# A change to a kernel

A Trainium2 kernel in raw Bass. Each change is traced through the code before it is run; then its result is given, and at the end why.

## The inputs

From the reference program:

~~~python
D_MODEL = 1024
BATCH = 1
SEQ = 256
DEPTH = 2
GRID_W = 64
HEAD_DIM = 128
ATTN_WIDTH = D_MODEL
N_HEADS = ATTN_WIDTH // HEAD_DIM
N_KV_HEADS = 2
GROUP = N_HEADS // N_KV_HEADS
KV_WIDTH = N_KV_HEADS * HEAD_DIM
Q_BLOCK = 128
ROPE_THETA = 10000.0
ROPE_HALF = HEAD_DIM // 2
POOL_WINDOWS = (2, 4, 8, 16)
N_POOL_GROUPS = 4
POOL_WIDTH = D_MODEL // 2
POOL_GROUP_DIM = POOL_WIDTH // N_POOL_GROUPS
IN_COLS = ATTN_WIDTH + 2 * KV_WIDTH + POOL_WIDTH + 2 * D_MODEL
N_PEER_HEADS = 8
PEER_QUERY_DIM = 512
SUBKEY_DIM = PEER_QUERY_DIM // 2
N_KEYS = 128
N_EXPERTS = N_KEYS * N_KEYS
PEER_TOPK = 16
TOKEN_BLOCK = 128
N_ADA = 6
EPS = 1e-6
DEPTH_2 = 4
N_MIXERS = 3
HEAD_DIM_2 = 64
ROT_DIM = HEAD_DIM_2 // 4
ROPE_THETA_2 = 500000.0
NORM_EPS = 1e-6
D_FF = 4 * D_MODEL
DIFF_HEADS = D_MODEL // (2 * HEAD_DIM_2)
DIFF_QK_WIDTH = DIFF_HEADS * 2 * HEAD_DIM_2
DIFF_V_DIM = 2 * HEAD_DIM_2
DIFF_IN = 2 * DIFF_QK_WIDTH + DIFF_HEADS * DIFF_V_DIM
DENSE_Q_BLOCK = 128
MOBA_TOPK = 3
def setup_inputs(seed=0):
    out = dict(first_inputs(seed))
    for name, value in second_inputs(seed + 1).items():
        if name != "x":
            out[name + "_2"] = value
    return out
def setup_inputs(seed=0):
    import zlib
    import numpy as np
    out = dict(_drawn_inputs(seed))
    spreads = {}
    factors = {'q_norm_w': 8.0,
     'k_norm_w': 8.0,
     'pool_scale': 2.972,
     'mlp_norm_g_2': 3.204,
     'diff_lam_q2_2': 4.059,
     'diff_subln_g_2': 3.852,
     'swa_b_in_2': 25.668,
     'swa_sinks_2': 18.377,
     'final_norm_g_2': 7.86}
    for name, (base, spread) in spreads.items():
        noise = np.random.default_rng([zlib.crc32(name.encode()), seed]).standard_normal(out[name].shape)
        drawn = base * np.exp(spread * noise) if base else spread * noise
        out[name] = __import__('jax').numpy.asarray(drawn.astype(out[name].dtype))
    for name, factor in factors.items():
        out[name] = (out[name] * factor).astype(out[name].dtype)
    return out
~~~

## The kernel

This version passes the check below. Parts that the changes do not touch are left out, as marked.

~~~python
from contextlib import ExitStack
import concourse.bass as bass
import numpy as np
from concourse import mybir
F32 = mybir.dt.float32
F32R = mybir.dt.float32r
I32 = mybir.dt.int32
U32 = mybir.dt.uint32
ALU = mybir.AluOpType
ACT = mybir.ActivationFunctionType
AX = mybir.AxisListType.X
P = 128
D = 1024
S = 256
NT = S // P
KC = D // P
UC = 512
RING = 4
# ... lines 19 to 41 left out
IN_UNITS = [(n * UC, UC) for n in range(6)]
# ... lines 43 to 112 left out
class Counts:
    def __init__(self, ring=RING):
        self.ring = ring
        self.unit = 0
        self.lin = 0
# ... lines 118 to 125 left out
        self.slot = [0] * ring
    def next_slot(self):
        s = self.unit % self.ring
# ... lines 129 to 147 left out
NCH = len(CHUNKS)
# ... lines 149 to 159 left out
INS1 = ["x", "c", "ada_w", "ada_b", "norm_mix_w", "w_in", "q_norm_w", "k_norm_w", "w_attn_o",
# ... lines 161 to 166 left out
def program(nc, T, out):
    with ExitStack() as ctx:
        def sb(name, shape, dt=F32):
            return ctx.enter_context(nc.sbuf_tensor(name, shape, dt))
        def sem(name):
            return ctx.enter_context(nc.semaphore(name))
# ... lines 173 to 187 left out
        ring = sb("ring", [P, RING, KC, UC])
# ... lines 189 to 194 left out
        cact = sb("cact", [P, KC])
# ... lines 196 to 198 left out
        sm = sb("sm", [P, 2, NT, S])
        pr = sb("pr", [P, 2, NT, S])
        pT = sb("pT", [P, 2, NT, S])
# ... lines 202 to 223 left out
        lin = ctx.enter_context(nc.psum_tensor("lin", [P, 4, 512], F32))
        psT = ctx.enter_context(nc.psum_tensor("psT", [P, 2, 512], F32))
        psS = ctx.enter_context(nc.psum_tensor("psS", [P, 2, 512], F32))
# ... lines 227 to 229 left out
        mT = pT[:, :, :, :].rearrange("p a b s -> p (a b) s")
        mixT = xn[:, 0, :].rearrange("p (g s) -> p g s", s=S)
        qTx = sm[:, :, :, :].rearrange("p a b s -> p (a b) s")
        skT = [pT[:, 0, :, :].rearrange("p a (b k) -> p (a b) k", k=NKEY),
# ... lines 234 to 236 left out
        skn = ring[:, 2, 0:2, :].rearrange("p j (q d) -> p j q d", q=2)
# ... lines 238 to 241 left out
        small = pT[:, 1, :, :].rearrange("p a s -> p (a s)")
# ... lines 243 to 245 left out
        ring3 = ring[:, 3, :, :].rearrange("p k n -> p (k n)")
        ring2 = ring[:, 2, 2:8, :].rearrange("p k n -> p (k n)")
        pr1 = pr[:, :, :, :].rearrange("p a b s -> p (a b s)")
        sm1 = sm[:, 1, :, :].rearrange("p t s -> p (t s)")
# ... lines 250 to 253 left out
        one_col = tops[:, 0, 0:1]
# ... lines 255 to 258 left out
        def tr_bank(b):
            return (psT, psS)[b // 4 % 2][:, b // 2 % 2, :]
        def gqa_bank(b):
            return {8: psT[:, 0, :], 0: psT[:, 1, :], 2: psT[:, 0, :], 4: psT[:, 1, :], 6: psS[:, 1, :]}[b]
        def swa_bank(b):
            return {8: psS[:, 1, :], 0: psT[:, 0, :], 2: psT[:, 1, :], 4: lin[:, 2, :], 6: lin[:, 3, :]}[b]
# ... lines 265 to 273 left out
        def query_slot(h):
            return (h - 1) % 2
        def query_weights(h):
            return ring[:, query_slot(h), :, :] if h else query0
        def idx_at(cb):
            return psS[:, 0, 32 * (cb % 2):32 * (cb % 2) + TOPK]
        def w_at(cb):
            return psS[:, 0, 32 * (cb % 2) + 16:32 * (cb % 2) + 32]
        mixw = sm[:, 0, :, :].rearrange("p t s -> p (t s)").rearrange("p (g n) -> p g n", g=NPG)
        ones = prow[:, :]
        late_at = [proj[:, b % 2, (b // 2) * 2 * UC:(b // 2 + 1) * 2 * UC].rearrange("p (k n) -> p k n", n=UC) for b in range(4)]
        late_at += [cst("pool")[:, b * 2 * UC:(b + 1) * 2 * UC].rearrange("p (k n) -> p k n", n=UC) for b in range(2)]
        mix_sums = modc[:, 0:4 * NMIX]
        mix_acc = [cst("causal"), cst("band"), pr[:, 0, :, :].rearrange("p a b -> p (a b)"), rope_t[:, :, :].rearrange("p a n -> p (a n)")[:, UC:2 * UC]]
        ada_acc = rope_t[:, :, :].rearrange("p (a b) n -> p a (b n)", a=2)
        sc2 = xn[:, :, :].rearrange("p t (b n) -> p (t b) n", n=256)
        bias_row = vbuf[:, 0:2, :].rearrange("p a d -> p (a d)")
        def split_tensor(name, shape, at):
            return nc.alloc_sbuf_tensor_at(name, shape, F32R, offset=at)
        ws = split_tensor("weights_split", [P, NPC, 2, D], ring_at + 2 * 4 * KC * UC)
        xh = split_tensor("xT_high", [P, KC, S], xT_at)
        xl = split_tensor("xT_low", [P, KC, S], vbuf_at + 2 * 4 * D)
        xl1 = split_tensor("first_xT_low", [P, KC, S], tokb_at)
        a_s = split_tensor("act_split", [P, 2, 2, 4 * S], proj_at)
        def raw_unit(slot):
            if slot < 2:
                return ring[:, slot, :, :].rearrange("p k n -> p (k n)")
            return vbuf[:, 4 * slot - 8:4 * slot - 4, :].rearrange("p b d -> p (b d)")
        def xT_full(g):
            buf = (pr, pT)[g // 2][:, :, :, :].rearrange("p a b s -> p (a b) s")
            return buf[:, 2 * (g % 2):2 * (g % 2) + 2, :]
        def square_scrap(i):
            if i < 8:
                return xn[:, 1, i * P:(i + 1) * P]
            return pr1[:, (i - 8) * P:(i - 7) * P] if i < 16 else sm1[:, (i - 16) * P:(i - 15) * P]
        def rl(b):
            return proj[:, 1, b * 1024:(b + 1) * 1024]
        def raw_piece(slot, p, kind, w):
            if kind == "block":
                return ring[:, slot, :, p * P:(p + 1) * P]
            return ring[:, slot, :, :].rearrange("p k n -> p (k n)")[:, p * w:(p + 1) * w]
        def part(p, which, kind, w):
            a = ws[:, p, which, 0:w]
            return a.rearrange("p (k n) -> p k n", k=KC) if kind == "block" else a
        s_const = sem("const_loaded")
        s_tables = sem("tables_loaded")
        s_c = sem("c_loaded")
        s_wide = sem("wide_params_loaded")
# ... lines 322 to 327 stand in the diff
        mix_done = sem("next_mix_sum_done")
        gates_read = sem("second_gate_rows_read")
        q0_ld = sem("first_query_weights_loaded")
        q_ld = [sem(f"query_slot_loaded{i}") for i in range(2)]
        s_pool = sem("pool_windows_loaded_again")
        s_masks = sem("masks_loaded")
        s_par = sem("params_loaded")
        s_poolw = sem("pool_weights_loaded")
        ld = [sem(f"ring_slot_loaded{i}") for i in range(RING)]
        x_ready = sem("x_ready")
        n_sq = sem("norm_squares")
        n_rec = sem("norm_reciprocal")
        n_rstd = sem("norm_rstd")
        xn_ready = sem("xn_ready")
        tr_done = sem("transposed")
        tr_used = sem("transposes_copied")
        lin_done = sem("linear_done")
        lin_used = sem("linear_copied")
        p_tr = sem("params_transposed")
        p_col = sem("params_in_columns")
        s_cact = sem("c_activated")
        s_ada = sem("ada_done")
        acc_ready = sem("ada_partial_sums_ready")
        qk_ready = sem("qk_ready")
        hn_sq = sem("head_norm_mean_ready")
        hn_rs = sem("head_norm_rstd_ready")
        sc_done = sem("scores_done")
        sc_used = sem("scores_copied")
        sm_max = sem("score_max_ready")
        ex_done = sem("exp_done")
        pn_done = sem("probs_ready")
        pt_copied = sem("probs_transposed_copied")
        pt_done = sem("probs_transposed")
        pv_done = sem("heads_done")
        pv_used = sem("heads_copied")
        pl_mm = sem("pool_matmuls")
        pl_cp = sem("pool_copied")
        tok_ready = sem("attention_rows_ready")
        merged_ready = sem("merged_ready")
        x0_ready = sem("first_tile_x_ready")
        rec0_ready = sem("first_tile_reciprocal")
        rstd0_ready = sem("first_tile_rstd")
        ps0_done = sem("first_tile_scores_done")
        ps0_used = sem("first_tile_scores_copied")
        sk_ld = [sem(f"sub_keys_loaded{i}") for i in range(2)]
        sk_done = sem("sub_keys_transposed")
        sk_used = sem("sub_keys_copied")
        q_done = sem("peer_query_done")
# ... lines 376 to 443 left out
        def _(sp):
            def unit(u, src, *free):
                slot, _ = UNIT_AT[u]
                if free:
                    sp.wait_ge(*free)
                    if free[0] is lo_ready:
                        sp.wait_ge(lo3_ready, free[1] // 3)
                sp.dma_start((raw_unit(slot) if u[0] == "in" or u in FIRST_ADA else ring[:, slot, :, :].rearrange("p k n -> p (k n)"))
                             .rearrange("p (k n) -> p k n", k=KC), src).then_inc(ld[slot], 16)
            def cols_of(w, lo, n):
                return w.rearrange("(k p) n -> p k n", p=P)[:, :, lo:lo + n]
            sp.dma_start(cact[:, :], T["c"].rearrange("a (k p) -> p (a k)", p=P)).then_inc(s_c, 16)
            def params(l):
                sp.dma_start(prow[0:48, :], T["ada_b"][l].rearrange("(r j) -> r j", j=P)).then_inc(s_par, 16)
                sp.dma_start(prow[48:56, :], T["norm_mix_w"][l].rearrange("(r j) -> r j", j=P)).then_inc(s_par, 16)
                sp.dma_start(prow[56:64, :], T["norm_ffn_w"][l].rearrange("(r j) -> r j", j=P)).then_inc(s_par, 16)
                sp.dma_start(prow[64:72, :], T["c"].rearrange("a (r j) -> (a r) j", j=P)).then_inc(s_par, 16)
                sp.dma_start(prow[72:76, :], T["pool_scale"][l].rearrange("(r j) -> r j", j=P)).then_inc(s_par, 16)
            for n in range(NMIX):
                sp.dma_start(ring[:, n, :, :], cols_of(T["ada_w"][0], n * UC, UC)).then_inc(pre_ld[n], 16)
                if n == 1:
                    params(0)
                if n == 2:
                    sp.dma_start(x[:, :, :], T["x"][0].rearrange("(t p) d -> p t d", p=P)).then_inc(s_const, 16)
                    sp.dma_start(const[:, 0:P], T["consts"][:, 0:P]).then_inc(s_const, 16)
            sp.wait_ge(pre_acc, 1)
            def first_unit(w):
                for p in range(NPC):
                    sp.dma_start(ring[:, 0, 2 * p:2 * p + 2, :], cols_of(w, 0, UC)[:, 2 * p:2 * p + 2, :]).then_inc(in0_ld[p], 16)
            first_unit(T["w_in"][0])
            sp.dma_start(const[:, P:CRES], T["consts"][:, P:CRES]).then_inc(s_tables, 16)
            sp.dma_start(posi[:, :], T["positions_2"].rearrange("a (t p) -> p (a t)", p=P)).then_inc(s_rows, 16)
            sp.dma_start(sinks[:, :], T["swa_sinks_2"].to_broadcast([P, 16])).then_inc(s_rows, 16)
            sp.dma_start(rows2[0:32, :], T["attn_norm_g_2"].rearrange("l (r j) -> (l r) j", j=P)).then_inc(s_rows, 16)
            sp.dma_start(rows2[32:64, :], T["mlp_norm_g_2"].rearrange("l (r j) -> (l r) j", j=P)).then_inc(s_rows, 16)
            for slot in range(2):
                sp.dma_start(rows2[64 + 8 * slot:72 + 8 * slot, :], T["diff_subln_g_2"][slot:slot + 1, :].to_broadcast([8, P])).then_inc(s_rows, 16)
            for l in range(DEPTH):
                def w_in(n, *free):
                    unit(("in", n), cols_of(T["w_in"][l], n * UC, UC), *free)
                def ada(n, *free):
                    unit(("ada", n), cols_of(T["ada_w"][l], n * UC, UC), *free)
                def split(n):
                    return lo_ready, 3 * (n + 1)
                def summed(n):
                    return acc_ready, SUM_AT["ada", n] + 1
                if l:
                    sp.wait_ge(last_sum, l)
                ada(4)
# ... lines 493 to 499 stand in the diff
                for g in range(2):
                    lo = (3 * g + 2) * D
                    sp.dma_start(rowb[:, g, :], T["ada_b"][l][lo:lo + D].rearrange("(a d) -> a d", a=1).to_broadcast([P, D])).then_inc(s_wide, 16)
                w_in(2, *split(0))
                ada(6, *summed(4))
                w_in(3, *split(1))
                ada(7, *summed(5))
                if l:
                    sp.dma_start(cst("pool"), T["consts"][:, COFF["pool"][0]:COFF["pool"][1]]).then_inc(s_pool, 16)
                w_in(4, *split(2))
                w_in(5, *split(3))
                ada(8, *summed(6))
                w_in(6, *split(4))
                ada(9, *summed(7))
                w_in(7, *split(5))
                unit(("o", 0), cols_of(T["w_attn_o"][l], 0, UC), *split(6))
                unit(("o", 1), cols_of(T["w_attn_o"][l], UC, UC), *split(7))
                sp.wait_ge(*summed(8))
                sp.dma_start(poolw, T["w_pool_o"][l].rearrange("(k p) n -> p k n", p=P)).then_inc(s_poolw, 16)
                unit(("w", 0), cols_of(T["w_out"][l], 0, UC), lin_done, 8)
                unit(("w", 1), cols_of(T["w_out"][l], UC, UC))
                def query_load(h):
                    sp.dma_start(query_weights(h), cols_of(T["w_query"][l], h * UC, UC)).then_inc(q_ld[query_slot(h)] if h else q0_ld, 16)
                def keys_load(h):
                    sp.dma_start((pr if h < 2 else skn)[:, h % 2, :, :], T["sub_keys"][l][h].rearrange("q n d -> n q d")).then_inc(sk_ld[h % 2], 16)
                def late_quarters(*quarters):
                    for j in quarters if l + 1 < DEPTH else [j for j in quarters if j < 8]:
                        if LATE_BEFORE[j] is not None:
                            sp.wait_ge(late_read, LATE_BEFORE[j] + 1)
                        n, k = j // 4, 2 * (j % 4)
                        src = cols_of(T["ada_w"][l], (10 + n) * UC, UC) if n < 2 else cols_of(T["ada_w"][l + 1], (n - 2) * UC, UC)
                        sp.dma_start(late_at[LATE_BUF[j]], src[:, k:k + 2, :]).then_inc(late_ld[LATE_BUF[j]], 16)
                sp.wait_ge(tr_used, 4 + 5)
                late_quarters(0, 1)
                sp.wait_ge(pv_done, GQA.nout)
                late_quarters(2, 3, 4, 5)
                keys_load(0)
                late_quarters(6, 7)
                query_load(0)
                keys_load(1)
                late_quarters(*range(8, 16), 22, 23, 16, 17)
                sp.wait_ge(s_ada, SUM_AT["ada", 11] + 1)
                sp.dma_start(m8[:, :], T["consts"][:, CRES:CW]).then_inc(s_m8, 16)
                late_quarters(18, 19, 20, 21)
                sp.wait_ge(lin_done, 8 + 7)
                query_load(1)
                sp.wait_ge(lin_done, 8 + 10)
                query_load(2)
# ... lines 548 to 567 left out
                first_unit(T["w_in"][l + 1] if l + 1 < DEPTH else T["diff_w_in_2"][0])
# ... lines 569 to 574 left out
            for i, m in enumerate(MIXERS2):
# ... lines 576 to 581 left out
                w_in, w_o, units = {0: (T["diff_w_in_2"], T["diff_w_out_2"], IN_UNITS),
                                    1: (T["moba_w_in_2"], T["moba_w_out_2"], IN_UNITS),
                                    2: (T["swa_w_in_2"], T["swa_w_out_2"], SWA_UNITS)}[i % 3]
                def unit2(src, kc=KC, cols=UC):
# ... lines 586 to 588 left out
                    dst = ring[:, slot, :, :].rearrange("p k n -> p (k n)")[:, 0:kc * cols]
                    sp.dma_start(dst.rearrange("p (k n) -> p k n", k=kc), src).then_inc(ld[slot], 16)
                for n, (lo, cols) in enumerate(units):
# ... lines 592 to 594 left out
                    unit2(cols_of(w_in[slot], lo, cols), cols=cols)
# ... lines 596 to 606 left out
                with sp.Fori(0, 3) as r:
                    for k, src in enumerate((down[2 * r], up[2 * r + 2], down[2 * r + 1], up[2 * r + 3])):
                        wait_loop(sp, lo_ready, 16 * r + NPC * (u0 + k - RING2 + 1))
                        at = (u0 + k) % RING2
                        dst = ring[:, at, :, :].rearrange("p k n -> p (k n)")
# ... lines 612 to 620 left out
        def _(pe):
# ... lines 622 to 676 left out
            def three(out_ap, lhs, rhs, first, last):
                pe.matmul(out_ap, lhs[0], rhs[0], start=first, stop=False, skip_group_check=True)
                pe.matmul(out_ap, lhs[1], rhs[0], start=False, stop=False, skip_group_check=True)
                return pe.matmul(out_ap, lhs[0], rhs[1], start=False, stop=last, skip_group_check=True)
# ... lines 681 to 704 left out
            def attention(C, m, v_piece=None, late=None, v_at=DENSE_AT, early=None):
# ... lines 706 to 708 left out
                for i in range(m.nsub + 4):
# ... lines 710 to 713 left out
                    if i < m.nsub:
                        g = C.sc + i
                        qb, kb, lo, hi = m.score_operands(i)
                        if g >= 2:
                            pe.wait_ge(sc_used, g - 1)
                        for t in range(NT):
                            n = m.keys(t)
                            mm = pe.matmul(psS[:, g % 2, t * S:t * S + n], qkT[lo:hi, qb, t * P:(t + 1) * P],
                                           qkT[lo:hi, kb, 0:n], start=True, stop=True)
                        mm.then_inc(sc_done, 1)
                    o = m.head_at(i, 2)
                    if o is not None:
                        g = C.out + o
                        pe.wait_ge(*((ex_done, C.sc + o + 1) if m.join == 1 else (pn_done, C.pn + o + 1)))
                        if g >= 2:
                            pe.wait_ge(pt_copied, g - 1)
                        for n, (kt, t) in enumerate(m.blocks()):
                            mm = pe.transpose(psT[:, g % 2, n * P:(n + 1) * P],
                                              pr[:, g % 2, t, kt * P:(kt + 1) * P], ident)
                        mm.then_inc(pt_done, 1)
                    if early is not None and i == m.nsub + 2:
                        early()
                    o = m.head_at(i, 3)
                    if o is not None:
                        if v_piece is not None and o * m.width in (0, UC):
                            pe.wait_ge(lin_used, C.lin - (o == 0))
                        values(C, m, o)
                C.sc += m.nsub
                C.out += m.nout
                C.pn += m.nout if m.join == 2 else 0
            def values(C, m, o):
                g = C.out + o
                pe.wait_ge(pt_copied, g + 1)
                if g >= 2:
                    pe.wait_ge(pv_used, g - 1)
                a, b = m.v_at(o)
                probsT = pT[:, g % 2, :, :].rearrange("p a s -> p (a s)")
                for t in range(NT):
                    mine = [(n, kt) for n, (kt, tt) in enumerate(m.blocks()) if tt == t]
                    for n, kt in mine:
                        mm = pe.matmul(lin[:, g % 2, t * m.width:(t + 1) * m.width],
                                       probsT[:, n * P:(n + 1) * P], proj[:, kt, a:b],
                                       start=(kt == 0), stop=(kt == mine[-1][1]))
                mm.then_inc(pv_done, 1)
            def mix_sum(n, first=False):
                acc = ada_acc[:, 0, :] if first else mix_acc[n]
                pe.wait_ge(*((pre_acc, n // 2 + 1) if first else (mix_acc_ready, n + 1)))
                for j in range(4):
# ... lines 762 to 776 stand in the diff
                                   start=False, stop=True, skip_group_check=True)
                mm.then_inc(pre_sum, 1)
            def ada_sum(n):
                q = SUM_AT["ada", n]
                pe.wait_ge(acc_ready, q + 1)
                acc = ada_acc[:, q % 2, :]
                row = {4: psS[:, 1, :], 5: psT[:, 1, :], 10: psS[:, 1, :], 11: psS[:, 1, :]}
                if n in row:
                    mm = pe.matmul(row[n], ones, acc, start=True, stop=True)
                else:
                    for j in range(4):
                        mm = pe.matmul(psS[:, 0, 4 * n + j:4 * n + j + 1], acc[:, j * P:(j + 1) * P], ones[:, 0:1],
                                       start=True, stop=True)
# ... lines 790 to 797 stand in the diff
                pe.wait_ge(s_par, 80)
                pe.transpose(psT[:, 0, 0:76], prow[0:76, :], ident[0:76, 0:76]).then_inc(p_tr, 1)
# ... lines 800 to 806 stand in the diff
                        if p == 2 and 1 <= n < 5:
                            ada_sum(3 + n)
                        if p == 3 and n == 7:
                            ada_sum(8)
                    return at
                for n in range(8):
                    first_linear(C, n, sums_in(n))
                    if n == 4:
                        pe.wait_ge(gate_read, 1)
                        pe.wait_ge(s_pool if l else s_tables, 16)
                        pe.wait_ge(lin_used, 4)
                        for g in range(NPG):
                            for kt in range(NT):
                                lo = COFF["pool"][0] + (g * NT + kt) * S
                                mm = pe.matmul(psT[:, g // 2, (g % 2) * S:(g % 2 + 1) * S],
                                               proj[:, kt, 1536 + g * P:1536 + (g + 1) * P], const[:, lo:lo + S],
                                               start=(kt == 0), stop=(kt == NT - 1))
                        mm.then_inc(pl_mm, 1)
                    if n == 5:
                        pe.wait_ge(pl_cp, 1)
                        pe.wait_ge(s_wide, 80)
                        for g in range(NPG):
                            mm = pe.matmul(psT[:, g // 2, (g % 2) * S:(g % 2 + 1) * S], mixw[:, g, :], mT[:, g, :],
                                           start=True, stop=True)
                        mm.then_inc(pl_mm, 1)
                pe.wait_ge(pl_cp, 2)
                pe.wait_ge(qk_ready, 1)
                gqa_columns(C, 8)
                gqa_columns(C, 0)
                ada_sum(9)
                for i in range(3):
                    gqa_columns(C, 2 + 2 * i, C.tr - 1 if i < 2 else None)
                pe.wait_ge(lin_used, C.lin)
                attention(C, GQA)
                pe.wait_ge(pt_copied, C.out)
                pe.wait_ge(pv_used, 4)
                tr0, lin0 = C.tr, C.lin
                later = l + 1 < DEPTH
                def token_group(g):
                    tr_group(C, [tokb[:, t, (2 * g + b) * P:(2 * g + b + 1) * P] for b in range(2) for t in range(NT)])
                def half_linear(bank, t, lhs, kc, rhs, at=None):
                    for k in range(kc):
                        if at is not None:
                            at(k)
                        mm = pe.matmul(lin[:, bank, :], lhs[:, k, t * P:(t + 1) * P], rhs[:, k, :],
                                       start=(k == 0), stop=(k == kc - 1))
                    C.lin += 1
                    mm.then_inc(lin_done, 1)
                def row_group(bank, src):
# ... lines 856 to 870 left out
                def out_columns(u):
                    slot, landed = UNIT_AT["w", u]
                    pe.wait_ge(ld[slot], landed)
                    return ring[:, slot, :, :]
                def early_keys(h):
                    pe.wait_ge(sk_ld[h], 16)
                    for q in range(2):
                        for c in range(2):
                            mm = pe.transpose(psS[:, 1, (2 * q + c) * NKEY:(2 * q + c + 1) * NKEY],
                                              pr[:, h, q, c * P:(c + 1) * P], ident)
                    mm.then_inc(sk_done, 1)
                def tile_query(h, t):
                    w = query_weights(h)
                    for b in range(4):
                        for k in range(KC):
                            mm = pe.matmul(psS[:, 1, b * P:(b + 1) * P], w[:, k, b * P:(b + 1) * P],
                                           xT[:, k, t * P:(t + 1) * P], start=(k == 0), stop=(k == KC - 1))
                    mm.then_inc(q_done, 1)
                def tile_scores(h, t):
                    pe.wait_ge(q_used, 1 + CHUNKS.index((h, t)))
                    for q in range(2):
                        for c in range(2):
                            mm = pe.matmul(psS[:, 1, (2 * t + q) * NKEY:(2 * t + q + 1) * NKEY],
# ... lines 894 to 896 left out
                def query_keys(h):
# ... lines 898 to 904 left out
                    for q in range(2):
                        for c in range(2):
                            mm = pe.transpose(psS[:, 1, (2 * q + c) * NKEY:(2 * q + c + 1) * NKEY],
# ... lines 908 to 910 left out
                def query_rows(h, part):
# ... lines 912 to 916 left out
                    for k in range(KC):
                        mm = pe.matmul(psS[:, 1, (b % 2) * S:(b % 2 + 1) * S], query_weights(h)[:, k, b * P:(b + 1) * P],
# ... lines 919 to 921 left out
                def key_scores(h):
                    pe.wait_ge(q_used, 2 * h + 2)
                    for t in range(NT):
                        for q in range(2):
                            for c in range(2):
                                mm = pe.matmul(psS[:, 1, (2 * t + q) * NKEY:(2 * t + q + 1) * NKEY],
# ... lines 928 to 930 left out
                def indices_by_pair(c):
# ... lines 932 to 934 left out
                    pe.matmul(idx_at(c), rep_i[:, c % 2, :], cst("g16"), start=True, stop=True,
                              skip_group_check=True).then_inc(it_done, 1)
                def weights_by_pair(c):
# ... lines 938 to 940 left out
                    pe.matmul(w_at(c), rep_w, cst("g16"), start=True, stop=True, skip_group_check=True).then_inc(wt_done, 1)
                def expert_sum(c):
                    t = CHUNKS[c][1]
                    last = c >= NCH - NT
                    pe.wait_ge(wst_ready, c + 1)
                    for s in range(NSET):
# ... lines 947 to 951 left out
                        for half in range(2):
                            for b in range(4):
                                mm = pe.matmul(lin[32 * b:32 * b + 32, 2 * half + t, :], wst[:, c % 2, 4 * b + s, :],
                                               vrow(SETROWS * s + b)[:, half * 512:(half + 1) * 512], start=False, stop=last and s == NSET - 1,
                                               skip_group_check=True)
# ... lines 957 to 975 left out
                for k in range(KC):
# ... lines 977 to 982 left out
                    for u in range(2):
                        mm = pe.matmul(lin[:, u, :], xT[:, k, 0:P], ring[:, u, k, :], start=(k == 0), stop=(k == KC - 1))
# ... lines 985 to 998 left out
                def second_tile_attn(k0, k1):
                    for k in range(k0, k1):
                        mm = pe.matmul(lin[:, 2, :], xT[:, k, P:2 * P], ring[:, 0, k, :], start=(k == 0), stop=(k == KC - 1))
# ... lines 1002 to 1033 left out
                half_linear(1, 1, xT, KC, ring[:, 1, :, :])
# ... lines 1035 to 1069 left out
                for b in range(4):
                    mm = pe.matmul(lin[:, b, :], ident, cst("zero"), start=True, stop=False, skip_group_check=True)
# ... lines 1072 to 1088 left out
            def row_groups(C, first, used=None):
# ... lines 1090 to 1093 left out
                for k in range(2 * first, 2 * first + 4, 2):
# ... lines 1095 to 1118 left out
            for i, m in enumerate(MIXERS2):
# ... lines 1120 to 1181 left out
                def up(n, b, q0):
                    if not (isinstance(n, int) and n + ub < 2):
                        wait_loop(pe, rl_done, n + (ub - 1))
                    for p in range(NPC):
                        wait_loop(pe, lo_ready, q0 + (p + 1))
                        for k in range(KC):
                            w = [ws[:, p, q, k * P:(k + 1) * P] for q in range(2)]
                            mm = three((psS, psT)[b][:, p // 2, (p % 2) * S:(p % 2 + 1) * S], w,
                                       (xh[:, k, :], xl[:, k, :]), k == 0, k == KC - 1)
                        mm.then_inc(pc_used, 1)
                def first_up(q0):
                    if ub:
                        pe.wait_ge(rl_done, ub - 1)
                    for kh in range(2):
                        for p in range(NPC):
# ... lines 1197 to 1200 left out
                            for k in range(4 * kh, 4 * kh + 4):
                                w = [ws[:, p, q, k * P:(k + 1) * P] for q in range(2)]
                                mm = three(psS[:, p // 2, (p % 2) * S:(p % 2 + 1) * S], w,
# ... lines 1204 to 1237 left out
                for b in range(4):
                    pe.matmul(lin[:, b, 0:2], ident, cst("zero")[:, 0:2], start=True, stop=False, skip_group_check=True)
# ... lines 1240 to 1249 left out
        def _(act):
# ... lines 1251 to 1259 left out
                    act.activation(st[:, 11:12], ident[:, 0:1], ACT.Sqrt)
                n = C.norm
                for t in range(NT):
                    if t:
                        act.wait_ge(n_sq, 2 * n + 1)
                    elif n:
                        act.wait_ge(n_rstd, n)
                    if layer is not None:
                        wait_loop(act, x_done, 2 * layer + (t + 1), alone=True)
                    act.activation(tokb[:, 0, :], x[:, t, :], ACT.Square, accum_out=st[:, t:t + 1]).then_inc(n_sq, 1)
                act.wait_ge(n_rec, n + 1)
                act.activation(st[:, 4:6], st[:, 2:4], ACT.Sqrt).then_inc(n_rstd, 1)
                C.norm += 1
                C.xn += 2
            def attention(C, m, beside=None):
                for i in range(m.nsub + 2):
                    if beside is not None:
                        beside(i)
                    if m.head_at(i, 1) is not None:
                        g = C.out + m.head_at(i, 1)
                        act.wait_ge(pt_done, g + 1)
                        if g >= 2:
                            act.wait_ge(pv_done, g - 1)
                        n = P * len(m.blocks())
                        act.activation(pT[:, g % 2, :, :].rearrange("p a s -> p (a s)")[:, 0:n], psT[:, g % 2, 0:n],
                                       ACT.Copy).then_inc(pt_copied, 1)
                    if i < m.nsub:
                        g = C.sc + i
                        act.wait_ge(*((sm_max, i + 1) if m is SWA else (sc_used, g + 1)))
                        o = C.out + i // m.join
                        if m.join == 1:
                            if o >= 2:
                                act.wait_ge(pt_done, o - 1)
                        elif i >= 4:
                            act.wait_ge(pn_done, C.pn + i // 2 - 1)
                        for t in range(NT):
                            if m.join == 1:
                                to = pr[:, g % 2, t, 0:m.keys(t)]
                            else:
                                to = pair_exp(i, t)[:, 0:m.keys(t)]
                            low = (st[:, 12 + 2 * (g % 2) + t:13 + 2 * (g % 2) + t] if m is SWA else smax[:, g % 2, t:t + 1])
                            a = act.activation(to, sm[:, g % 2, t, 0:m.keys(t)], ACT.Exp, bias=low, scale=-1.0,
                                               accum_out=esum[:, i, t:t + 1])
                        if m is SWA:
                            a = act.activation(esink[:, i, :], st[:, 12 + 2 * (g % 2):14 + 2 * (g % 2)],
                                               ACT.Exp, bias=sinks[:, i:i + 1])
                        a.then_inc(ex_done, 1)
                C.sc += m.nsub
                C.out += m.nout
# ... lines 1309 to 1319 stand in the diff
                        if l == 0:
                            act.wait_ge(*((pre_acc, 2) if p < 2 else (pre_sum, NMIX)))
                        elif p == 0:
                            act.wait_ge(last_sum, l)
                        act.wait_ge(in0_ld[p], 16 * l + 16)
                    elif p == 0:
                        act.wait_ge(ld[slot], landed)
                    if n:
                        act.wait_ge(*((pc_used, 3 * (n - 1) + p + 1) if p < NPC - 1 else (lin_done, n)))
                    act.activation(part(p, 0, "flat", D), raw_unit(slot)[:, p * D:(p + 1) * D], ACT.Copy).then_inc(hi_ready, 1)
                for p in range(NPC):
                    first_high(0, p)
                for p in range(NPC):
                    act.wait_ge(xf_ready, p + 1)
                    act.activation(xh[:, 2 * p:2 * p + 2, :].rearrange("p k s -> p (k s)"),
                                   xT_full(p).rearrange("p k s -> p (k s)"), ACT.Copy).then_inc(xh_ready, 1)
                for n in range(8):
                    if n < 7:
                        for p in range(NPC):
                            first_high(n + 1, p)
                    if n == 3:
                        act.wait_ge(hn_sq, 1)
                        act.activation(st[:, 44:64], st[:, 24:44], ACT.Sqrt).then_inc(hn_rs, 1)
                    act.wait_ge(lin_done, C.lin + 1)
                    pair = 2 * (C.lin % 2)
                    a = act.activation(proj[:, :, n * UC:(n + 1) * UC], lin[:, pair:pair + 2, :],
                                       ACT.Copy if n < 4 else ACT.Sigmoid)
                    a.then_inc(lin_used, 1)
                    C.lin += 1
                    if n == 2:
                        act.wait_ge(lin_used, 3)
                        for t in range(NT):
                            for h in range(NQ1 + NKV1):
                                i = 10 * t + h
                                a = act.activation(square_scrap(i), proj[:, t, h * P:(h + 1) * P], ACT.Square,
                                                   accum_out=st[:, 24 + i:25 + i])
                        a.then_inc(hd_sq, 1)
                    if n == 4:
                        act.wait_ge(pl_mm, 1)
                        act.activation(mT.rearrange("p a s -> p (a s)"), x_row, ACT.Copy).then_inc(pl_cp, 1)
                    if n == 5:
                        act.wait_ge(pl_mm, 2)
                        act.wait_ge(p_col, 1)
                        for g in range(NPG):
                            a = act.activation(mixT[:, g, :], psT[:, g // 2, (g % 2) * S:(g % 2 + 1) * S], ACT.Copy, scale=pcol[:, 72 + g:73 + g])
                        a.then_inc(pl_cp, 1)
                attention(C, GQA)
                act.activation(st[:, 11:12], ident[:, 0:1], ACT.Sqrt)
                def norm_row(t, ready, rec, rstd):
# ... lines 1369 to 1372 left out
                def keys_copy(h):
                    act.wait_ge(sk_done, h + 1)
                    act.activation(skT[h % 2].rearrange("p a k -> p (a k)"), psS[:, 1, :], ACT.Copy).then_inc(sk_used, 1)
                def tile_query_copy(h, t):
                    act.wait_ge(q_done, 1 + CHUNKS.index((h, t)))
                    act.activation(qTx[:, :, t * P:(t + 1) * P], psS[:, 1, :].rearrange("p (b n) -> p b n", b=4), ACT.Copy).then_inc(q_used, 1)
                def query_copies(h):
                    keys_copy(h)
                    for half in range(2):
                        act.wait_ge(q_done, 2 * h + half + 1)
                        lo = 2 - 2 * half
                        act.activation(qTx[:, lo:lo + 2, :].rearrange("p a s -> p (a s)"), psS[:, 1, :], ACT.Copy).then_inc(q_used, 1)
                def token_rows(t):
                    act.activation(x_row, tokb[:, t, :], ACT.Copy).then_inc(xr_ready, 1)
# ... lines 1387 to 1442 left out
            def high_at(slot, landed, q0, kind, w, first=False, pieces=range(NPC)):
# ... lines 1444 to 1448 left out
                for p in pieces:
                    if first_of_all:
                        act.wait_ge(in0_ld[p], 16 * DEPTH + 16)
                    if not first:
                        wait_loop(act, pc_used, q0 + (p + 1 - NPC))
                    act.activation(part(p, 0, kind, w), raw_piece(slot, p, kind, w), ACT.Copy).then_inc(hi_ready, 1)
            def high(kind="flat", w=D):
                q0 = NPC * C.unit
                slot, landed = C.next_slot()
                high_at(slot, landed, q0, kind, w, first=(q0 == 0))
            def high_with_xT(C, gains, kind="flat", w=D):
                q0 = NPC * C.unit
                slot, landed = C.next_slot()
                high_at(slot, landed, q0, kind, w, first=(q0 == 0), pieces=range(0, 2))
                xT_high(C, gains, 0, 4)
                high_at(slot, landed, q0, kind, w, first=(q0 == 0), pieces=range(2, NPC))
                xT_high(C, gains, 4, KC)
            def xT_high(C, gains, k0=0, k1=KC, banks=None):
                for k in range(k0, k1, 2):
                    act.wait_ge(tr_done, C.tr + 1)
                    src = psT[:, C.tr % 2, :] if banks is None else banks[k // 2]
                    if gains is None:
                        a = act.activation(xh[:, k:k + 2, :].rearrange("p k s -> p (k s)"), src, ACT.Copy)
                    else:
                        for b in range(2):
                            a = act.activation(xh[:, k + b, :], src[:, b * S:(b + 1) * S], ACT.Copy,
# ... lines 1475 to 1477 left out
            for i, m in enumerate(MIXERS2):
# ... lines 1479 to 1485 left out
                def projected(n, done):
                    act.wait_ge(pc_used, done)
                    pair = 2 * (C.lin % 2)
                    for t in range(NT):
                        a = act.activation(proj[:, t, n * UC:(n + 1) * UC], lin[:, pair + t, :], ACT.Copy, scale=st[:, 4 + t:5 + t])
# ... lines 1491 to 1530 left out
                def relu(n, b):
# ... lines 1532 to 1534 left out
                    act.activation(rl(b), (psS, psT)[b][:, :, :].rearrange("p b n -> p (b n)"), ACT.Relu).then_inc(rl_done, 1)
                def act_high(n, b):
                    wait_loop(act, sq_done, n + (ub + 1))
                    act.activation(a_s[:, b, 0, :], rl(b), ACT.Copy).then_inc(ahi_done, 1)
# ... lines 1539 to 1568 left out
        def _(dve):
# ... lines 1570 to 1668 left out
            def xT_low(C, gains, k0=0, k1=KC, banks=None):
                for k in range(k0, k1, 2):
# ... lines 1671 to 1690 left out
            def attention(C, m, after=None, beside=None):
                for i in range(m.nsub + 4):
                    if beside is not None:
                        beside(i)
                    if i < m.nsub:
# ... lines 1696 to 1699 left out
                        for t in range(NT):
                            n = m.keys(t)
                            mask = cst(m.mask)[:, t * S:t * S + n]
                            ins = dve.tensor_tensor_reduce(sm[:, g % 2, t, 0:n], psS[:, g % 2, t * S:t * S + n], mask, -1.0, 3e38,
# ... lines 1704 to 1773 left out
            def partial_sums(acc, w, ready, half=None):
                if half != 1:
                    link(dve.tensor_scalar(acc, w[0], cact[:, 0:1], None, ALU.mult))
                for k in {None: range(1, len(w)), 0: range(1, KC // 2), 1: range(KC // 2, KC)}[half]:
                    ins = dve.scalar_tensor_tensor(out=acc, in0=w[k], scalar=cact[:, k:k + 1], in1=acc,
# ... lines 1779 to 1792 left out
            def late_quarters(lo, hi, last):
                for j in range(lo, min(hi, last)):
# ... lines 1795 to 1802 left out
                    for b in range(2):
                        k, w = 2 * (j % 4) + b, late_at[LATE_BUF[j]][:, b, :]
                        if k == 0:
                            ins = dve.tensor_scalar(acc, w, cact[:, 0:1], None, ALU.mult)
                        else:
                            ins = dve.scalar_tensor_tensor(out=acc, in0=w, scalar=cact[:, k:k + 1], in1=acc, op0=ALU.mult, op1=ALU.add)
# ... lines 1809 to 1812 left out
            def mod_columns(a, w):
# ... lines 1814 to 1816 left out
                sums = psS[:, 0, lo:lo + 16] if a else mix_sums[:, :]
# ... lines 1818 to 1825 left out
            dve.memset(one_col, 1.0).then_inc(pchain, 1)
# ... lines 1827 to 1829 left out
            def first_mix_unit(n):
                dve.wait_ge(pre_ld[n], 16)
                if n == 2:
                    dve.wait_ge(pre_sum, 2)
                partial_sums(ada_acc[:, n % 2, :], [ring[:, n, k, :] for k in range(KC if n < 3 else KC // 2)], pre_acc)
# ... lines 1835 to 1837 left out
            for l in range(DEPTH):
# ... lines 1839 to 1844 left out
                if l == 0:
# ... lines 1846 to 1848 left out
                    dve.wait_ge(pre_sum, NMIX)
                    link(dve.tensor_copy(mix_sums[:, :], psS[:, 0, 256:256 + 4 * NMIX]))
# ... lines 1851 to 1883 left out
                gate_row(0, 0, psS[:, 1, :])
# ... lines 1885 to 2007 left out
                gate_row(1, 0, psS[:, 1, :])
                dve.sem_inc(gates_read, 1)
                norm_row(0)
                gate_row(1, 1, psS[:, 1, :])
# ... lines 2012 to 2023 left out
                def topk_part(c, part):
                    h, t = CHUNKS[c]
                    cb = c % 4
                    if part == 0 and c < 4:
                        dve.wait_ge(ps0_done, c + 1)
                        link(dve.tensor_copy(topb[:, 2 * t:2 * t + 2, 0, :], psS[:, 1, 2 * t * NKEY:(2 * t + 2) * NKEY].rearrange("p (a n) -> p a n", n=NKEY)))
                        dve.sem_inc(ps0_used, 1)
                    elif part == 0 and t == 0:
                        dve.wait_ge(ps_done, h - 1)
                        link(dve.tensor_copy(topb[:, :, 0, :], psS[:, 1, :].rearrange("p (a n) -> p a n", n=NKEY)))
# ... lines 2034 to 2136 left out
                if later:
                    dve.wait_ge(mix_done, NMIX)
                    link(dve.tensor_copy(mix_sums[:, :], psS[:, 0, 256:256 + 4 * NMIX]))
# ... lines 2140 to 2439 left out
~~~

## The check

Each version is built for the chip and then run in the instruction-level simulator with its race detector on. The run must end, and the outputs must be finite and agree with the reference within bounds. A version can fail by a data race, a semaphore race, a deadlock, NaN or inf, wrong values, a read of memory that it has not written, or a refusal by the build. The simulator fills memory that was never written with NaN and refuses most reads of bytes that still belong to an earlier tile.

## Change 1, to the kernel above

~~~diff
--- before.py
+++ after.py
@@ -322,6 +322,8 @@
         pre_ld = [sem(f"first_mix_unit_loaded{i}") for i in range(NMIX)]
         pre_acc = sem("first_mix_partial_sums_ready")
         pre_sum = sem("first_mix_sums_done")
+        pre_row = sem("first_mix_row_done")
+        pre_copied = sem("first_mix_row_copied")
         late_ld = [sem(f"late_unit_quarter_loaded{i}") for i in range(6)]
         late_read = sem("late_unit_quarter_read")
         mix_acc_ready = sem("next_mix_partial_sums_ready")
@@ -493,7 +495,7 @@
                 sp.dma_start(wrow[:, 0, :], T["q_norm_w"][l].rearrange("(a d) -> a d", a=1).to_broadcast([P, HD1])).then_inc(s_wide, 16)
                 sp.dma_start(wrow[:, 1, :], T["k_norm_w"][l].rearrange("(a d) -> a d", a=1).to_broadcast([P, HD1])).then_inc(s_wide, 16)
                 sp.dma_start(mixw[:, :, :], T["pool_mix_w"][l].rearrange("g c d -> c g d")).then_inc(s_wide, 16)
-                w_in(1, pre_sum, 2)
+                w_in(1, pre_row, 1)
                 ada(5)
                 if l:
                     sp.wait_ge(x_done, 2 * l + 2)
@@ -762,15 +764,20 @@
                     mm = pe.matmul(psS[:, 0, 256 + 4 * n + j:256 + 4 * n + j + 1], acc[:, j * P:(j + 1) * P],
                                    one_col if first else cst("iota")[:, 1:2], start=True, stop=True, skip_group_check=True)
                 mm.then_inc(pre_sum if first else mix_done, 1)
-            def mix_columns(n, k0):
+            def mix_row(n, k0):
                 pe.wait_ge(pre_ld[n], 16)
+                for k in range(k0, KC):
+                    mm = pe.matmul(lin[0:1, n // 2, :], cact[:, k:k + 1], ring[:, n, k, :], start=(k == k0), stop=(k == KC - 1))
+                mm.then_inc(pre_row, 1)
+            def mix_columns(n, first, last):
+                pe.wait_ge(pre_copied, n // 2 + 1)
                 for j in range(4):
-                    for k in range(k0, KC):
-                        mm = pe.matmul(psS[:, 0, 256 + 4 * n + j:256 + 4 * n + j + 1], ring[:, n, k, j * P:(j + 1) * P], cact[:, k:k + 1],
-                                       start=(k == k0 and (j == 0 or k0 == 0)), stop=(k == KC - 1 and k0 == 0), skip_group_check=True)
-                if k0 == 0:
+                    mm = pe.matmul(psS[:, 0, 256 + 4 * n + j:256 + 4 * n + j + 1], sm[0:1, n // 2, :, :].rearrange("p t s -> p (t s)")[:, j * P:(j + 1) * P],
+                                   one_col[0:1, :], start=first and (last or j == 0), stop=last, skip_group_check=True)
+                if last:
                     mm.then_inc(pre_sum, 1)
             def last_mix_rest():
+                mix_columns(3, True, False)
                 pe.wait_ge(pre_acc, 3)
                 for j in range(4):
                     mm = pe.matmul(psS[:, 0, 256 + 12 + j:256 + 13 + j], ada_acc[:, 1, j * P:(j + 1) * P], one_col,
@@ -790,8 +797,9 @@
                 mm.then_inc(s_ada, 1)
             pe.wait_ge(pchain, 2)
             pe.wait_ge(s_cact, 1)
-            mix_columns(1, 0)
+            mix_row(1, 0)
             mix_sum(0, first=True)
+            mix_columns(1, True, True)
             pe.wait_ge(s_const, 32)
             for l in range(DEPTH):
                 C = Counts()
@@ -800,7 +808,7 @@
                 C.tr = 0
                 if l == 0:
                     mix_sum(2, first=True)
-                    mix_columns(3, KC // 2)
+                    mix_row(3, KC // 2)
                 norm(C, None if l else last_mix_rest)
                 def sums_in(n):
                     def at(p):
@@ -1309,11 +1317,17 @@
                 C.pn += m.nout if m.join == 2 else 0
             act.wait_ge(s_c, 16)
             act.activation(cact[:, :], cact[:, :], ACT.Silu).then_inc(s_cact, 1)
+            def mix_row_copy(i):
+                act.wait_ge(pre_row, i + 1)
+                act.activation(sm[0:1, i, :, :].rearrange("p t s -> p (t s)"), lin[0:1, i, :], ACT.Copy).then_inc(pre_copied, 1)
+            mix_row_copy(0)
             act.wait_ge(s_const, 32)
             for l in range(DEPTH):
                 C = Counts()
                 chain[0] = 0
                 norm(C, l)
+                if l == 0:
+                    mix_row_copy(1)
                 def first_high(n, p):
                     slot, landed = UNIT_AT["in", n] if n else (0, None)
                     if n == 0:
~~~

### Trace

1. The hunks, in order.
 - Semaphores: `pre_row` and `pre_copied` are added.
 - SP: `w_in(1, pre_sum, 2)` becomes `w_in(1, pre_row, 1)`.
 - PE helpers: `mix_row` writes `lin[0:1, n // 2, :]` from `cact` and `ring[:, n]`. `mix_columns` now reads `sm[0:1, n // 2]` and `one_col[0:1, :]`, and writes psS bank 0, columns 256 on. `last_mix_rest` begins with `mix_columns(3, True, False)`.
 - PE prologue: `mix_row(1, 0)`, `mix_sum(0)`, `mix_columns(1, True, True)`.
 - PE, l = 0: `mix_row(3, KC // 2)` replaces `mix_columns(3, KC // 2)`.
 - ACT: `mix_row_copy(i)` moves `lin[0:1, i, :]` to `sm[0:1, i]`; i = 0 comes before `act.wait_ge(s_const, 32)`, i = 1 after `norm(C, l)`.

2. Shapes. In `mix_row(1, 0)`, lhsT is `cact[:, k:k+1]` = [128, 1], rhs is `ring[:, 1, k, :]` = [128, 512], and the output is [1, 512] fp32, which is 2048 bytes, one bank. k runs 0..7 with start at 0 and stop at 7. For n = 3, k runs 4..7 with start at 4. `mix_columns` takes lhsT [1, 128] from partition 0 and rhs [1, 1] from partition 0, giving [128, 1]. The row holds NT*S = 512 floats and j slices it at 0, 128, 256, 384. These are legal, and mathematically the row moved into columns equals the former direct columns.

3. First writes. `cact` is ordered by `pe.wait_ge(s_cact, 1)`. `one_col` is written by `dve.memset(one_col, 1.0).then_inc(pchain, 1)`, and PE waits `pchain` at 2. `sm[0:1, 0]` is written by ACT before `pre_copied` reaches 1, which is what `mix_columns(1, ...)` awaits. Nothing unwritten is read here.

4. Does reordering the `pre_sum` increments hurt a waiter? `mix_sum(0)` now gives 1 and `mix_columns(1)` gives 2; both come from PE in order. DVE's `if n == 2: dve.wait_ge(pre_sum, 2)` protects `ada_acc[:, 0]`, read by `mix_sum(0)`, which is finished by the value 2. `mix_sum(2)` makes 3 and the rest makes 4 = NMIX. This closes.

5. SP's weaker wait. The slot from which `mix_row(1)` reads is `ring[:, 1]`. `pre_row` = 1 is attached to its last matmul, and the Trainium skill's tensor engine page says matmuls start and complete in program order, so all eight reads are done. The `ring` side of `w_in(1, pre_row, 1)` holds, as far as the unseen `UNIT_AT` places that unit in slot 1.

6. PSUM groups. Bank 0 of psS: `mix_columns(1, True, True)` has start on every j, each column finished by one matmul, so later clears only drop bits. `mix_columns(3, True, False)` has start only at j = 0 (`first and (last or j == 0)`); that clears the bank's bits, so j = 1..3 overwrite and set theirs. The following matmuls in `last_mix_rest` have `start=False` and add. The skill's PSUM page describes exactly this clearing without touching data. Closed.

7. lin banks. Bank 0 is read by ACT in copy 0, bank 1 in copy 1. PE's later matmuls into lin come after `mix_columns(3, ...)`, which waits `pre_copied` at 2, provided `last_mix_rest` runs within `norm` as its argument suggests; the body of PE's `norm` is left out. ACT itself reads lin only in order with its own copies.

8. Who else owns the bytes of `sm[0:1, 0, :, :]`? The name list gives `mixw = sm[:, 0, :, :].rearrange("p t s -> p (t s)").rearrange("p (g n) -> p g n", g=NPG)`. That is 512 floats in each of the 128 partitions, and partition 0 of it is exactly the destination of `mix_row_copy(0)`. Its writer is `sp.dma_start(mixw[:, :, :], T["pool_mix_w"][l]...).then_inc(s_wide, 16)`, which starts in layer 0 too.

9. Is that DMA held until the scratch row is dead? SP's order for l = 0 is: the four `pre_ld` loads with params and constants; `sp.wait_ge(pre_acc, 1)`; `first_unit`; tables and rows loads; `ada(4)` with no `free`; the two `wrow` DMAs; the `mixw` DMA; and only then `w_in(1, pre_row, 1)`. `if l: sp.wait_ge(last_sum, l)` does not run. So the only wait in front is `pre_acc` at 1.

10. Does `pre_acc` = 1 imply the row copy or its reading? It comes from DVE's `first_mix_unit(0)`, which waits `pre_ld[0]` and sums `ring[:, 0]`. DVE does not wait on `pre_row`, `pre_copied` or `pre_sum` before that; its `pre_sum` wait is for n == 2 only. The copy instead depends on `pre_ld[1]`, eight PE matmuls and ACT's wait. The two chains are independent.

11. The reverse direction: does ACT or PE wait for the DMA before touching `sm`? `mix_row_copy(0)` waits only `pre_row`, and `mix_columns(1)` only `pre_copied`. The `s_wide` wait on PE (`pe.wait_ge(s_wide, 80)`) stands much later, at n == 5. Thus ACT's write and PE's read of `sm[0:1, 0]` are unordered with the DMA's write of the same 2048 bytes. If the DMA lands between copy and read, the sums of unit 1 are wrong; if it lands before the copy, row 0 of the pool mixing weights is lost. Even a benign timing leaves the pair unordered. Before the change no `sm` access is printed ahead of this DMA in layer 0, so the DMA needed no guard there.

12. The second row, `sm[0:1, 1]`: `mixw` covers index 0 only. `square_scrap` uses `sm1` from i = 16 on, on ACT after `lin_used` reaches 3, later than PE's read in `last_mix_rest` if that sits in `norm`. No conflict is shown.

13. Could a cycle come first? Prologue: ACT copy 0 needs `pre_row` 1, PE gives it without ACT beyond `s_cact`; no cycle. In layer 0, `pre_copied` 2 needs ACT's `norm`, which waits `n_rec` from DVE, while DVE waits `pre_sum` at NMIX at a place around lines 1839 to 1850, partly left out. If DVE's reciprocal comes before that wait, no cycle exists; the printed lines show none.

14. Weighing: the certain fault is the unordered overlap of ACT's write (and PE's read) of `sm[0:1, 0]` with SP's `mixw` DMA in layer 0, present on every schedule as a missing order. Wrong values would be only its consequence under some timings. The forecast is that the race detector reports a data race on `sm`.

Verdict before the run: it fails with a data race (chance of passing: 4 in 100).

### Result

The version failed with a data race.

~~~text
RaceCondition: Single-core race (core 0)
WRITE(sm) without proper synchronization with prior op WRITE(sm) that updates wide_params_loaded to 48, but this WRITE only waited on wide_params_loaded >= 0. The prior op is SDMA packets on HWDGE queue of SP (qSPDynamicHW) engines 0,1,2,3,4,5,6,7,8,9,10,11,12,13,14,15 (#26 on engine 0).
Prior Instruction I-84 :  SP DMACopy out=[dt.float32@sm_set:[[1024, 128], [128, 4], [1, 128]]] in=[dt.float32@in_pool_mix_w_set:[[128, 128], [16384, 4], [1, 128]]] queue=qSPDynamicHW mode=Copy oob_is_err=True cce_op=AluOpType.bypass single_packet=False ant_dge_precooked=True  update:S[wide_params_loaded]+=16
Current Instruction I-10254 : ACT Activation wait:S[first_mix_row_done]>=1 out=[dt.float32@sm_set:[[1024, 1], [1, 512]]] in=[dt.float32@lin_set:[[2048, 1], [1, 512]], 0, 1, 0] func=ActivationFunctionType.Copy  update:S[first_mix_row_copied]++1
~~~

## Trying a fix

Steps 8 to 11 of the trace found this fault. I-84 is the `mixw` DMA, whose `s_wide` increment brings it to 48; I-10254 is `mix_row_copy(0)`, which waits on `pre_row` only. The DMA must follow PE's read of the row, which `pre_sum` = 2 reports; `w_in(1)` can stay ahead.

~~~diff
--- before.py
+++ after.py
@@ -495,6 +495,7 @@
                 sp.dma_start(wrow[:, 0, :], T["q_norm_w"][l].rearrange("(a d) -> a d", a=1).to_broadcast([P, HD1])).then_inc(s_wide, 16)
                 sp.dma_start(wrow[:, 1, :], T["k_norm_w"][l].rearrange("(a d) -> a d", a=1).to_broadcast([P, HD1])).then_inc(s_wide, 16)
+                w_in(1, pre_row, 1)
+                sp.wait_ge(pre_sum, 2)
                 sp.dma_start(mixw[:, :, :], T["pool_mix_w"][l].rearrange("g c d -> c g d")).then_inc(s_wide, 16)
-                w_in(1, pre_row, 1)
                 ada(5)
                 if l:
~~~

ACT's copy precedes `pre_copied` = 1, PE's read follows it and ends at `pre_sum` = 2, so the DMA comes after both. PE reaches 2 without any load behind the new wait, so no cycle arises, and `s_wide` still totals 80. Later loads, `ada(5)` first, regain their former `pre_sum` order. The remaining risk is `w_in(1)` in its unseen slot, the second row in `sm`, or a cycle through the left-out parts of `norm`. Chance of passing: 80 in 100.

The patched version passed the check.

The pass confirms that ordering the `mixw` DMA behind `pre_sum` at 2 cures the race in the simulator; the patched version was not run on a chip. `w_in(1)` keeps the earlier wait of the change, but `ada(5)` and SP's later loads give theirs up. "The DMA must follow" holds only while both share the bytes: row 0 could use `sm[0:1, 1]`, with ACT's second copy waiting for `pre_sum` at 2.

## Why change 1 failed

The rule behind the message: two accesses to the same bytes, at least one of them a write, must be ordered one way or the other, or they must not share bytes. The message names the DMA as the prior write only because it came first in that run; the patch orders it last.

A chip could be harmed too, depending on timing (not run): a skill page says engines synchronise only through semaphores. Copy after DMA overwrites partition 0 of the pool mixing weights; DMA between copy and PE's read gives wrong sums; only a DMA after the read is harmless.

The trace in hindsight. Steps 8 to 11 decided it: the alias `mixw`, the single `pre_acc` wait before the DMA, and no wait on `s_wide` before the copy.

Step 5 rested on the unseen `UNIT_AT`, step 7 on PE's left-out `norm` body, step 12 on where the rest is summed, and step 13 on left-out DVE lines; step 4's "4 = NMIX" uses a constant not printed. The patched version keeps the semaphores, the lin banks and both scratch rows of those steps and changes only SP's order, so its pass settles those doubts for the simulator.

To carry over. When a change borrows part of a buffer as scratch, list every alias of those bytes, such as `mixw` on `sm[:, 0]`, and look for what orders each access through an alias, by an engine or by a DMA, with the new write and read.
